# A change to a kernel

A Trainium2 kernel in raw Bass. Each change is traced through the code before it is run; then its result is given, and at the end why.

## The inputs

From the reference program:

~~~python
D_MODEL = 1024
BATCH = 1
SEQ = 512
DEPTH = 2
GRID_W = 64
CTX_LEN = 256
HEAD_DIM = 64
ROPE_THETA = 10000.0
Q_BLOCK = 128
RMS_EPS = 1e-6
H_A = 8
NOPE_A = 64
ROPE_A = 32
V_A = 64
Q_LORA = 384
KV_LORA = 256
H_B = 8
KV_B = 2
G_B = H_B // KV_B
AB_IN = Q_LORA + KV_LORA + ROPE_A + H_B * HEAD_DIM + 2 * KV_B * HEAD_DIM
AB_OUT = H_A * V_A + H_B * HEAD_DIM
H_C = 16
WIN_R = 8
WIN_C = 16
C_WIDTH = H_C * HEAD_DIM
N_GROUPS = 4
EXPERTS_PER_GROUP = 8
N_EXPERTS = N_GROUPS * EXPERTS_PER_GROUP
TOP_K = 2
D_EXPERT = 512
MOE_BLOCK = 128
N_EVEN = (DEPTH + 1) // 2
N_ODD = DEPTH // 2
RET_HEADS = 4
RET_HEAD_DIM = 128
RET_CHUNK = 128
DSA_HEADS = 8
DSA_HEAD_DIM = 64
DSA_PATTERNS = ((128, 1), (512, 4), (2048, 16))
DSA_BLOCK = 128
T5_BUCKETS = 32
T5_MAX_DIST = 2048
MLSTM_HEADS = 4
MLSTM_HEAD_DIM = 256
MLSTM_CHUNK = 128
MLSTM_CONV = 4
D_FF = 2816
FFN_CONV = 3
LN_EPS = 1e-5
DEEPNORM_ALPHA = (2.0 * DEPTH) ** 0.25
DEEPNORM_BETA = (8.0 * DEPTH) ** -0.25
N_ODD_2 = DEPTH // 2
def setup_inputs(seed=0):
    out = dict(first_inputs(seed))
    for name, value in second_inputs(seed + 1).items():
        if name != "x":
            out[name + "_2"] = value
    return out
def setup_inputs(seed=0):
    import zlib
    import numpy as np
    out = dict(_drawn_inputs(seed))
    spreads = {}
    factors = {'norm_mix': 2.919,
     'mla_q_norm': 5.634,
     'mla_kv_norm': 3.095,
     'gqa_q_norm': 6.619,
     'gqa_k_norm': 6.248,
     'na_rpb': 8.0,
     'moe_b_rg': 8.0,
     'moe_b_re': 4.073,
     'rel_bias_2': 6.45,
     'odd_conv_w_2': 5.348,
     'ffn_conv_b_2': 8.0}
    for name, (base, spread) in spreads.items():
        noise = np.random.default_rng([zlib.crc32(name.encode()), seed]).standard_normal(out[name].shape)
        drawn = base * np.exp(spread * noise) if base else spread * noise
        out[name] = __import__('jax').numpy.asarray(drawn.astype(out[name].dtype))
    for name, factor in factors.items():
        out[name] = (out[name] * factor).astype(out[name].dtype)
    return out
~~~

## The kernel

This version passes the check below. Parts that the changes do not touch are left out, as marked.

~~~python
import math
from contextlib import ExitStack
import numpy as np
import concourse.bass as bass
from concourse import mybir
F32 = mybir.dt.float32
F32R = mybir.dt.float32r
I32 = mybir.dt.int32
ACT = mybir.ActivationFunctionType
ALU = mybir.AluOpType
AX = mybir.AxisListType
PART = 128
BANK = 512
D = 1024
DC = D // PART
CTX, SEQ = 256, 512
TOK = CTX + SEQ
CTX_T, SEQ_T, TOK_T = CTX // PART, SEQ // PART, TOK // PART
LAT = slice(CTX, TOK)
DEPTH = 2
# ... lines 21 to 32 left out
RET_H, RET_D = 4, 128
# ... lines 34 to 36 left out
ML_H, ML_D, ML_CONV = 4, 256, 4
D_FF, FFN_CONV = 2816, 3
FC = D_FF // PART
ALPHA = (2.0 * DEPTH) ** 0.25
# ... lines 41 to 51 left out
    at = {}
    for b, entries in enumerate(PARAM_BLOCKS):
        r = 0
        for name, rows in entries:
# ... lines 56 to 77 left out
def shape_constants():
    k = {}
    k["ident"] = np.eye(PART, dtype=np.float32)
# ... lines 81 to 93 left out
    at, band = np.arange(3 * GRID_W - 1)[None, :], np.zeros((BAND_ROWS, 3 * GRID_W - 1), np.float32)
# ... lines 95 to 121 left out
    def __init__(self, n, src, dst, gain, bias, sums, size, gated=None):
        self.gated = gated
        self.n, self.src, self.dst, self.gain, self.bias, self.sums, self.inv_n = n, src, dst, gain, bias, sums, 1.0 / size
class Load:
    def __init__(self, slot, source, ring, after):
        self.slot, self.source, self.ring, self.after = slot, source, ring, after
class Ready:
    def __init__(self, ahead):
        self.ahead, self.ring, self.after = ahead, None, None
class Product:
    def __init__(self, operands, shape, take, load, engine, finish):
        self.operands, self.shape, self.take, self.load, self.engine, self.finish = operands, shape, take, load, engine, finish
# ... lines 134 to 144 left out
        self.eng, self.sem, self.n = eng, sem, 0
# ... lines 146 to 156 left out
    def sb(name, shape, dt=F32):
        return ctx.enter_context(nc.sbuf_tensor(f"{tag}_{name}", shape, dt))
    def ps(name, shape):
        return ctx.enter_context(nc.psum_tensor(f"{tag}_{name}", shape, F32))
    def sem(name):
        sems.append(nc.alloc_semaphore(f"{tag}_{name}"))
        return sems[-1]
    return sb, ps, sem
def load_stage(nc, A, K, P):
    with ExitStack() as ctx:
        sb, ps, sem = scope(nc, ctx, "load")
        tokens = sb("tokens", [PART, TOK_T, D])
        rows = sb("rows", [PART, len(PARAM_BLOCKS), PART])
        turned = [ps(f"turned{n}", [PART, 4, PART]) for n in range(4)]
        const_in, tokens_in, rows_in = sem("const_in"), sem("tokens_in"), sem("rows_in")
        turned_ready, act_done, dve_done = sem("turned_ready"), sem("act_done"), sem("dve_done")
# ... lines 173 to 177 left out
        def _(sp):
            nonlocal n_const
            for name, tile in (("ident", P.ident), ("ones", P.ones), ("half_ones", P.half_ones)):
# ... lines 181 to 198 left out
        def take(n):
            if n < TOK_T * 2:
                t, half = n // 2, n % 2
                return P.x[:, half * 4:half * 4 + 4, t * PART:(t + 1) * PART], turned[n % 4][:]
            b = n - TOK_T * 2
            return P.cols[:, b * PART:b * PART + used[b]], turned[n % 4][:, 0, 0:used[b]]
        last_param = n_turns - len(PARAM_BLOCKS)
        @block.scalar
        def _(act):
            nonlocal n_rows
            for b, entries in enumerate(PARAM_BLOCKS):
                r = 0
                for name, n in entries:
                    if name.startswith("gqa"):
                        for half in (0, HEAD):
                            act.dma_start(rows[r:r + 1, b, half:half + HEAD], A[name]).then_inc(rows_in, 16)
                            n_rows += 16
                    else:
                        act.dma_start(rows[r:r + n, b, :], vectors[name]).then_inc(rows_in, 16)
                        n_rows += 16
                    r += n
            for n in range(0, n_turns, 2):
                act.wait_ge(turned_ready, n + 1)
                out, got = take(n)
                nc.scalar.activation(out, got, ACT.Copy).then_inc(act_done, 1)
            act.wait_ge((act_done, dve_done)[last_param % 2], last_param // 2 + 1)
            for w, name in enumerate(("c", "c_ctx")):
                at = P.col[name]
                nc.scalar.activation(P.cond[:, :, w], P.cols[:, at:at + DC], ACT.Silu).then_inc(silu_done, 1)
        @block.tensor
        def _(pe):
            pe.wait_ge(const_in, n_const)
            pe.wait_ge(tokens_in, 32)
            for n in range(n_turns):
                if n >= 4:
                    pe.wait_ge((act_done, dve_done)[n % 2], (n - 4) // 2 + 1)
                if n < TOK_T * 2:
                    t, half = n // 2, n % 2
                    for c in range(4):
                        at = (half * 4 + c) * PART
                        last = nc.tensor.transpose(turned[n % 4][:, c, :], tokens[:, t, at:at + PART], P.ident[:])
                else:
                    b = n - TOK_T * 2
                    if b == 0:
                        pe.wait_ge(rows_in, n_rows)
                    last = nc.tensor.transpose(turned[n % 4][:, 0, 0:used[b]], rows[0:used[b], b, :],
                                               P.ident[0:used[b], 0:used[b]])
                last.then_inc(turned_ready, 1)
        @block.vector
        def _(dve):
            nc.vector.memset(P.eps[:, 0:1], RMS_EPS).then_inc(eps_set, 1)
            nc.vector.memset(P.eps[:, 1:2], LN_EPS).then_inc(eps_set, 1)
            nc.vector.memset(P.zero[:], 0.0).then_inc(eps_set, 1)
            for n in range(1, n_turns, 2):
                dve.wait_ge(turned_ready, n + 1)
                out, got = take(n)
                nc.vector.tensor_copy(out, got).then_inc(dve_done, 1)
def conditioning_stage(nc, A, P):
    SLABS = 6 * D // BANK
    SLOTS_IN = 4
    TURNS = SLABS // SLOTS_IN
# ... lines 260 to 271 stand in the diff
            for l in range(DEPTH):
                w = rows_of(A["w_ada"][l])
                if l == 0:
                    for s in range(SLOTS_IN):
                        sp.dma_start(slab[s][:], w[:, :, s * BANK:(s + 1) * BANK]).then_inc(slab_in[s], 16)
                with sp.Fori(1 if l == 0 else 0, TURNS) as i:
                    for s in range(SLOTS_IN):
                        sp.wait_ge(acc_ready, (i + l * TURNS) * SLOTS_IN + s + 1 - SLOTS_IN)
# ... lines 280 to 313 stand in the diff
                    gain = P.cols[:, at:at + DC].unsqueeze(2).to_broadcast([PART, DC, 2])
                    nc.vector.scalar_tensor_tensor(P.scale[:, l, n, :, :], P.mod[:, l, sc * DC:(sc + 1) * DC, :], 1.0, gain,
                                                   ALU.add, ALU.mult).then_inc(scaled, 1)
            at = P.col["gqa_q_norm"]
            nc.vector.tensor_scalar(P.gq_gain[:], P.cols[:, at:at + 1], HEAD ** -0.5, None, ALU.mult).then_inc(scaled, 1)
def norm_stage(nc, P, tag, jobs, eps, center=False, ahead=None):
    C = max(len(j.src) for j in jobs)
    with ExitStack() as ctx:
        sb, ps, sem = scope(nc, ctx, tag)
        n_sq = 2 if C < DC else 1
        squares = [sb(f"squares{n}", [PART, C, BANK]) for n in range(n_sq)]
        root = [sb(f"root{n}", [PART, BANK]) for n in range(2)]
        total = [ps(f"total{n}", [PART, BANK]) for n in range(2)]
        mean = [ps(f"mean{n}", [PART, BANK]) for n in range(2)]
        squared, summed, rooted, inverted = sem("squared"), sem("summed"), sem("rooted"), sem("inverted")
        scaled, mean_ready, centered, shifted = sem("scaled"), sem("mean_ready"), sem("centered"), sem("shifted")
        gated = sem("gated")
        block = ctx.enter_context(nc.Block())
        first = np.cumsum([0] + [len(j.src) for j in jobs]).tolist()
        if ahead is not None:
            @block.sync
            def _(sp):
                ahead.start(sp)
        @block.scalar
        def _(act):
            for n, j in enumerate(jobs):
                if n >= n_sq:
                    act.wait_ge(summed, n - n_sq + 1)
                for c, src in enumerate(j.src):
                    if center:
                        act.wait_ge(centered, first[n] + c + 1)
                    nc.scalar.activation(squares[n % n_sq][:, c, 0:j.n], j.dst[c] if center else src, ACT.Square).then_inc(squared, 1)
                act.wait_ge(summed, n + 1)
                if n >= 2:
                    act.wait_ge(scaled, first[n - 1])
                nc.scalar.activation(root[n % 2][:, 0:j.n], total[n % 2][:, 0:j.n], ACT.Sqrt, scale=j.inv_n,
                                     bias=P.eps[:, eps:eps + 1]).then_inc(rooted, 1)
                if j.bias is not None:
                    for c, dst in enumerate(j.dst):
                        act.wait_ge(scaled, first[n] + c + 1)
                        nc.scalar.activation(dst, dst, ACT.Identity, bias=j.bias[c]).then_inc(shifted, 1)
        @block.tensor
        def _(pe):
            for n, j in enumerate(jobs):
                if center:
                    if n >= 2:
                        pe.wait_ge(centered, first[n - 1])
                    for c, src in enumerate(j.src):
                        last = nc.tensor.matmul(mean[n % 2][:, 0:j.n], j.sums[:], src, start=c == 0, stop=c == len(j.src) - 1)
                    last.then_inc(mean_ready, 1)
                if n >= 2:
                    pe.wait_ge(rooted, n - 1)
                for c in range(len(j.src)):
                    pe.wait_ge(squared, first[n] + c + 1)
# ... lines 368 to 371 left out
        def _(dve):
            for n, j in enumerate(jobs):
                if center:
                    dve.wait_ge(mean_ready, n + 1)
                    for c, src in enumerate(j.src):
                        nc.vector.scalar_tensor_tensor(j.dst[c], mean[n % 2][:, 0:j.n], -j.inv_n, src, ALU.mult, ALU.add).then_inc(centered, 1)
# ... lines 378 to 380 left out
                if center:
                    dve.wait_ge(squared, first[n + 1])
                for c, src in enumerate(j.src):
                    nc.vector.scalar_tensor_tensor(j.dst[c], j.dst[c] if center else src, j.gain[c], root[n % 2][:, 0:j.n],
                                                   ALU.mult, ALU.mult).then_inc(scaled, 1)
                if j.gated is not None:
                    dve.wait_ge(scaled, first[n + 1])
                    for c, (gate, dst) in enumerate(zip(*j.gated)):
                        nc.vector.tensor_tensor(dst, j.dst[c], gate, ALU.mult).then_inc(gated, 1)
def modulate_jobs(P, l, which, spans):
    return [NormJob(
# ... lines 392 to 395 left out
        bias=[P.mod[:, l, 3 * which * DC + c, w:w + 1] for c in range(DC)],
        sums=P.ones, size=D,
# ... lines 398 to 400 left out
HALF_SLAB = BANK // 2
def raw_slab(P, n):
    return P.ahead[:].rearrange("p (s a) (b n) -> p s (a b) n", s=2, n=HALF_SLAB)[:, n % 2]
class SplitProduct:
    def __init__(self, slab, operands, shape, take, engine=None, finish=None):
        self.slab, self.operands, self.shape, self.take, self.engine, self.finish = slab, operands, shape, take, engine, finish
def split_stage(nc, P, tag, x, slabs, products, first, engines=("act", "dve"), banks=8):
    n_x = x.shape[-1]
    with ExitStack() as ctx:
        sb, ps, sem = scope(nc, ctx, tag)
        x_hi, x_lo = (sb(f"x_{part}", [PART, DC, n_x], F32R) for part in ("hi", "lo"))
        w_hi, w_lo = ([sb(f"w_{part}{n}", [PART, DC, HALF_SLAB], F32R) for n in range(2)] for part in ("hi", "lo"))
        bank = [ps(f"bank{b}", [PART, BANK]) for b in range(banks)]
# ... lines 414 to 420 left out
        starts = [min(n for n, p in enumerate(products) if p.slab == h) for h in range(len(slabs))] + [len(products)]
# ... lines 422 to 428 left out
        def result(n):
            rows, cols = products[n].shape
            return bank[n % banks][0:rows, 0:cols]
        @block.tensor
        def _(pe):
            for n, p in enumerate(products):
                if n == starts[p.slab]:
                    pe.wait_ge(w_split, p.slab + 1)
# ... lines 437 to 439 left out
                w, x_parts = (w_hi[p.slab % 2], w_lo[p.slab % 2]), (x_hi, x_lo)
# ... lines 441 to 448 left out
        def _(dve):
            V = nc.vector
            link = Link(dve, step)
            def split(h):
                if h < 2:
                    first.wait(dve)
# ... lines 455 to 466 left out
            for n, p in enumerate(products):
                if n == starts[p.slab] and p.slab + 1 < len(slabs):
                    split(p.slab + 1)
# ... lines 470 to 472 left out
        if "act" in engines:
            @block.scalar
            def _(act):
                for n, p in enumerate(products):
# ... lines 477 to 479 left out
                    if p.finish is not None:
# ... lines 481 to 484 left out
def feature_slab(nc, products, slab, dst, spans, scale=None, func=None):
    for j in range(HALF_SLAB // PART):
        for t in spans:
            out = dst(j)[:, t]
            products.append(SplitProduct(
                slab, lambda w, x, j=j, t=t: [(w[:, c, j * PART:(j + 1) * PART], x[:, c, t]) for c in range(DC)],
                (PART, t.stop - t.start), activated(nc, out, func) if func else copy_to(nc, out, scale), "act" if func else None))
def token_slab(nc, products, slab, dst, tiles):
    for t in range(tiles):
        products.append(SplitProduct(
            slab, lambda w, x, t=t: [(x[:, c, t * PART:(t + 1) * PART], w[:, c, :]) for c in range(DC)],
            (PART, HALF_SLAB), copy_to(nc, dst(t))))
def product_stage(nc, P, tag, loads, products, engines=("act", "dve"), banks=8, ahead=None):
    with ExitStack() as ctx:
        sb, ps, sem = scope(nc, ctx, tag)
        bank = [ps(f"bank{b}", [PART, BANK]) for b in range(banks)]
        rings = sorted({ld.ring for ld in loads if ld.ring is not None})
# ... lines 502 to 512 left out
        def _(sp):
            if ahead is not None:
                ahead.start(sp)
            for ld in loads:
                if ld.ring is None:
                    continue
                if ld.after is not None:
                    sp.wait_ge(ready, ld.after + 1)
                sp.dma_start(ld.slot, ld.source).then_inc(loaded[ld.ring], 16)
        def result(n):
            p = products[n]
            p0, rows, cols = p.shape
            return bank[n % banks][p0:p0 + rows, 0:cols]
        @block.tensor
        def _(pe):
            have = -1
            for n, p in enumerate(products):
                if have < p.load:
                    for ld in loads[have + 1:p.load + 1]:
                        if ld.ring is None:
# ... lines 533 to 544 left out
        if "act" in engines:
            @block.scalar
            def _(act):
                for n, p in enumerate(products):
# ... lines 549 to 551 left out
                    if p.finish is not None:
# ... lines 553 to 562 left out
def copy_to(nc, dst, scale=None):
    def take(engine, result, link):
        if engine == "act":
            return nc.scalar.activation(dst, result, ACT.Copy, scale=1.0 if scale is None else scale)
        if scale is None:
# ... lines 568 to 574 left out
def add_scaled(nc, x, gate):
    def take(engine, result, link):
        return nc.vector.scalar_tensor_tensor(x, result, gate, x, ALU.mult, ALU.add)
    return take
def add_deep(nc, x):
    def take(engine, result, link):
        return nc.vector.scalar_tensor_tensor(x, x, ALPHA, result, ALU.mult, ALU.add)
# ... lines 582 to 584 left out
def product(operands, shape, take, load=0, engine=None, finish=None):
    return Product(operands, shape, take, load, engine, finish)
def wide(t):
    return [slice(0, CTX), slice(CTX, TOK)] if t == TOK else [LAT]
def rows_of(w):
    return w.rearrange("(c p) n -> p c n", p=PART)
def rope_stage(nc, P, tag, K, items, spread=None, also=None):
    with ExitStack() as ctx:
        sb, ps, sem = scope(nc, ctx, tag)
# ... lines 594 to 596 left out
        turned = [ps(f"turned{n}", [PART, BANK]) for n in range(2)]
# ... lines 598 to 602 left out
        def _(sp):
# ... lines 604 to 607 left out
            if also is not None:
                also(sp)
        @block.tensor
        def _(pe):
            pe.wait_ge(tables_in, 32 * len(kinds))
            for n, (x, p0, rows, kind) in enumerate(items):
                if n >= 2:
                    pe.wait_ge(rotated, n - 1)
                nc.tensor.matmul(turned[n % 2][p0:p0 + rows, :], swap["swap_" + kind][p0:p0 + rows, p0:p0 + rows], x,
                                 start=True, stop=True).then_inc(swapped, 1)
        @block.vector
        def _(dve):
            dve.wait_ge(tables_in, 32 * len(kinds))
            for n, (x, p0, rows, kind) in enumerate(items):
                r = slice(p0, p0 + rows)
# ... lines 623 to 625 left out
                nc.vector.tensor_tensor(by_sin[n % 2][r, :], turned[n % 2][r, :], sin, ALU.mult).then_inc(parts, 1)
                dve.wait_ge(parts, 2 * n + 2)
                nc.vector.tensor_tensor(x, by_cos[n % 2][r, :], by_sin[n % 2][r, :], ALU.add).then_inc(rotated, 1)
        if spread:
            @block.scalar
            def _(act):
                act.wait_ge(rotated, len(items))
                for src, dst in spread:
                    nc.scalar.activation(dst, src, ACT.Copy).then_inc(copied, 1)
class HeadPairs:
    def __init__(self, rows, halves, pairs, sources, keys, out, bias=None):
        self.rows, self.halves, self.pairs, self.sources, self.keys, self.out, self.bias = rows, halves, pairs, sources, keys, out, bias
        self.before = 0
        self.q = None
    def own(self, s):
        return slice(s * HEAD, (s + 1) * HEAD) if self.halves else slice(0, self.rows)
def each_turn(eng, runs, body):
    for r, run in enumerate(runs):
        end = run.pairs - 1
        before = (runs[r - 1], runs[r - 1].pairs - 1) if r else None
        behind = (runs[r + 1], 0) if r + 1 < len(runs) else None
        body((run, 0), before, (run, 1) if end else behind)
        if end > 1:
            with eng.Fori(1, end) as i:
# ... lines 650 to 652 left out
def attention_stage(nc, P, tag, runs, tiles, n_keys, ahead=None):
# ... lines 654 to 657 left out
    RESULT, TURNED = slice(0, HEAD), slice(PART, 2 * PART)
    biased = runs[0].bias is not None
    for r in range(1, len(runs)):
        runs[r].before = runs[r - 1].before + runs[r - 1].pairs
    if biased:
        per_tile = [len(runs[0].bias(0, u // NT, u % NT)) for u in range(U)]
        bias_steps = [sum(per_tile[:u + 1]) for u in range(U)]
    with ExitStack() as ctx:
        sb, ps, sem = scope(nc, ctx, tag)
        for r, run in enumerate(runs):
            run.q = [sb(f"q{r}{s}", [run.rows, n_q]) for s in range(2)]
        cleared = sem("cleared")
        v = [sb(f"v{s}", [PART, KC, HEAD]) for s in range(2)]
        lifted = [sb(f"lifted{n}", [PART, n_keys]) for n in range(2)] if biased else None
# ... lines 672 to 678 left out
        turned = ps("turned", [PART, 2 * BANK])
# ... lines 680 to 683 left out
        turned_ready, turned_taken = sem("turned_ready"), sem("turned_taken")
# ... lines 685 to 688 left out
        def tile_of(u, turn, before, behind):
            of = before if u < 0 else behind if u >= U else turn
            return None if of is None else (*of, u % U)
# ... lines 692 to 694 left out
        def _(sp):
# ... lines 696 to 703 left out
            for r, run in enumerate(runs):
                if r == 0:
                    for s in range(2):
                        stage_head(run, 0, s)
                    if ahead is not None:
# ... lines 709 to 711 left out
                if run.pairs > 1:
                    with sp.Fori(1, run.pairs) as i:
                        stage_pair(run, i)
        @block.tensor
        def _(pe):
            pe.sem_inc(turned_ready, TURNED0)
            pe.sem_inc(mixed_ready, MIXED0)
            pe.sem_inc(out_ready, OUT_READY0)
# ... lines 720 to 730 left out
            def turn(run, i, u):
# ... lines 732 to 734 left out
                for c in range(tiles[u % NT][1] // PART):
                    last = nc.tensor.transpose(turned[:, c * PART:(c + 1) * PART], raised[u % 2][:, c * PART:(c + 1) * PART], P.ident[:])
                last.then_inc(turned_ready, 1)
# ... lines 738 to 747 left out
            def turn_result(run, i, u):
                if u >= NT:
                    pe.wait_ge(divided, number(run, i, u) + 1 + DIVIDED0)
                    nc.tensor.transpose(mixed[u % 2][:, TURNED], heads[u - NT][:], P.ident[:]).then_inc(out_ready, 1)
            def body(turn_now, before, behind):
# ... lines 753 to 761 left out
                if behind is None:
# ... lines 763 to 765 left out
            pe.wait_ge(cleared, 2 * len(runs))
# ... lines 767 to 770 left out
        def _(act):
            act.sem_inc(exp_ready, EXP0)
            act.sem_inc(turned_taken, 1)
            act.sem_inc(out_taken, OUT_TAKEN0)
            if not biased:
                act.sem_inc(scores_free, 2)
            def exponent(run, i, u):
                n, keys = number(run, i, u), tiles[u % NT][1]
                act.wait_ge(top_ready, n + 1)
                act.wait_ge(turned_ready, n - 1 + TURNED0)
                src = lifted[u % 2] if biased else scores[u % 2]
                nc.scalar.activation(raised[u % 2][:, 0:keys], src[:, 0:keys], ACT.Exp, bias=top[:, u % 2:u % 2 + 1],
                                     accum_out=mass[:, u % 2:u % 2 + 1]).then_inc(exp_ready, 1)
                if not biased:
                    act.wait_ge(exp_ready, n + 1 + EXP0)
                    act.sem_inc(scores_free, 1)
            def copy_turned(run, i, u):
                n, keys = number(run, i, u), tiles[u % NT][1]
                act.wait_ge(turned_ready, n + 1 + TURNED0)
                act.wait_ge(mixed_ready, n - 1 + MIXED0)
                nc.scalar.activation(raised_t[u % 2][:, 0:keys // PART, :], turned[:, 0:keys].rearrange("p (c q) -> p c q", q=PART),
                                     ACT.Copy).then_inc(turned_taken, 1)
            def take_result(run, i, u):
                if u >= NT:
                    act.wait_ge(out_ready, (i + run.before) * NT + u - NT + 1 + OUT_READY0)
                    nc.scalar.activation(run.out(i, tiles[u - NT][0]), mixed[u % 2][:, TURNED], ACT.Copy).then_inc(out_taken, 1)
# ... lines 797 to 811 left out
        def _(dve):
            dve.sem_inc(divided, DIVIDED0)
            if biased:
                dve.sem_inc(scores_free, 2)
            def find_top(run, i, u):
# ... lines 817 to 820 left out
                if biased:
                    dve.wait_ge(exp_ready, n - 1 + EXP0)
                    src = lifted[u % 2]
                    for at, w, table in run.bias(i, s, t):
# ... lines 825 to 827 left out
                        elif len(table.shape) == 3:
                            r = table.shape[1]
                            nc.vector.tensor_tensor(dst.rearrange("p (r c) -> p r c", r=r), raw.rearrange("p (r c) -> p r c", r=r),
                                                    table, ALU.add).then_inc(biased_ready, 1)
                        else:
                            nc.vector.tensor_tensor(dst, raw, table, ALU.add).then_inc(biased_ready, 1)
                    dve.wait_ge(biased_ready, (i + run.before) * bias_steps[U - 1] + bias_steps[u])
                    dve.sem_inc(scores_free, 1)
# ... lines 836 to 858 left out
            for run in runs:
                for s in range(2):
                    if run.halves:
                        nc.vector.memset(run.q[s][run.own(1 - s), :], 0.0).then_inc(cleared, 1)
                    else:
                        dve.sem_inc(cleared, 1)
# ... lines 865 to 869 left out
        sb, _, _ = scope(nc, ctx, "l0")
# ... lines 871 to 955 left out
        tiles = [(t * PART, CTX if t < CTX_T else TOK) for t in range(TOK_T)]
        P.o = P.h
# ... lines 958 to 970 left out
def ab_out_slabs(P, w):
    rows_a, rows_b = H_A * V_A, w[H_A * V_A:].rearrange("(k h e) n -> k e h n", k=KV_B, e=HEAD)
    def pieces(n):
        slot, cols = raw_slab(P, n), slice(n * HALF_SLAB, (n + 1) * HALF_SLAB)
# ... lines 975 to 977 left out
def out_stage(nc, P, tag, slabs, o, spans, take, first):
    products = []
    for j in range(DC):
        slab, at = divmod(j * PART, HALF_SLAB)
# ... lines 982 to 984 left out
    split_stage(nc, P, tag, o, slabs, products, first, engines=("dve",))
# ... lines 986 to 988 left out
def expert_stage(nc, A, K, P, l, first_tok):
# ... lines 990 to 995 left out
    with ExitStack() as ctx:
        sb, _, sem = scope(nc, ctx, tag)
# ... lines 998 to 1010 left out
        def route():
            with ExitStack() as ctx:
# ... lines 1013 to 1015 left out
                earlier, count, token = sb("earlier", [PART, PART]), sb("count", [PART, PART]), sb("token", [PART, TOK_T])
                ROWS = 4
                h_rows = P.ahead[:].rearrange("p (n a) b -> p n (a b)", n=ROWS)
                turned = [ps(f"turned{n}", [PART, D]) for n in range(2)]
# ... lines 1020 to 1028 left out
                before = sb("before", [PART, NT + 1, N_EXPERTS])
# ... lines 1030 to 1047 left out
                consts_in, turned_ready, rows_act = sem("consts_in"), sem("turned_ready"), sem("rows_act")
# ... lines 1049 to 1056 left out
                def _(sp):
                    sp.dma_start(w_route[:, :, 0:N_GROUPS], rows_of(A["moe_w_rg"][l])).then_inc(consts_in, 16)
                    sp.dma_start(w_route[:, :, N_GROUPS:], rows_of(A["moe_w_re"][l])).then_inc(consts_in, 16)
                    sp.dma_start(b_route[:, 0:N_GROUPS], A["moe_b_rg"][l:l + 1, :].to_broadcast([PART, N_GROUPS])).then_inc(consts_in, 16)
                    sp.dma_start(b_route[:, N_GROUPS:], A["moe_b_re"][l:l + 1, :].to_broadcast([PART, N_EXPERTS])).then_inc(consts_in, 16)
# ... lines 1062 to 1064 left out
                    for t in range(NT):
                        sp.wait_ge(rows_act, 2 * t + 2)
# ... lines 1067 to 1074 left out
                def _(pe):
                    def turn(t):
                        at = first_tok + t * PART
                        if t >= 2:
                            pe.wait_ge(rows_act, 2 * t - 2)
                        for c in range(DC):
                            last = nc.tensor.transpose(turned[t % 2][:, c * PART:(c + 1) * PART], P.h[:, c, at:at + PART], P.ident[:])
                        last.then_inc(turned_ready, 1)
# ... lines 1083 to 1115 left out
                def _(act):
                    for t in range(NT):
                        act.wait_ge(turned_ready, t + 1)
                        if t >= ROWS:
                            act.wait_ge(rows_out[t % ROWS], 16 * (t // ROWS))
                        for half in range(2):
                            at = slice(half * BANK, (half + 1) * BANK)
                            nc.scalar.activation(h_rows[:, t % ROWS, at], turned[t % 2][:, at], ACT.Copy).then_inc(rows_act, 1)
# ... lines 1124 to 1128 left out
                def _(dve):
# ... lines 1130 to 1157 left out
                    V.tensor_tensor(either[:], chosen[:, 0], chosen[:, 1], ALU.add).then_inc(chosen_ready, 1)
# ... lines 1159 to 1183 left out
                    dve.sem_inc(placed, 1)
# ... lines 1185 to 1207 left out
        def blocks_run():
            with ExitStack() as ctx:
# ... lines 1210 to 1224 left out
                turned_ready, feats_act, feats_dve = sem("turned_ready"), sem("feats_act"), sem("feats_dve")
# ... lines 1226 to 1247 left out
                def extra_weights(sp, i):
                    e = nc.sync.value_load(extra_expert[0:1, bass.ds(i, 1)], min_val=0, max_val=N_EXPERTS - 1)
                    for w, src in ((w_gate, "moe_w_gate"), (w_up, "moe_w_up")):
                        sp.dma_start(w[0][:], A[src][l, bass.ds(e, 1)].rearrange("a (p c) n -> p (a c) n", c=DC)).then_inc(x_weights, 16)
                    sp.dma_start(w_down[0][:], A["moe_w_down"][l, bass.ds(e, 1)].rearrange("a (c p) n -> p (a c) n", p=PART)).then_inc(x_weights, 16)
                with ExitStack() as main:
# ... lines 1254 to 1268 left out
                    def _(pool):
                        for s in range(2):
                            nc.gpsimd.tensor_copy(token_now[s][:], slot_token[:, s:s + 1]).then_inc(index_ready, 1)
                            pool.wait_ge(index_ready, s + 1)
                            nc.gpsimd.indirect_dma_start(rows_in[s][:], None, P.h_dram[0:n_tok, :],
                                                         bass.IndirectOffsetOnAxis(ap=token_now[s][:], axis=0)).then_inc(gathered[s], 16)
                        with pool.Fori(0, PAIRS) as i:
                            for s in range(2):
                                pool.wait_ge(turned_ready, i * 2 + s + 1)
                                nc.gpsimd.tensor_copy(token_now[s][:], slot_token[:, bass.ds(i * 2 + s + 2, 1)]).then_inc(index_ready, 1)
                                pool.wait_ge(index_ready, i * 2 + s + 3)
                                pool.sem_inc(index_seen, 1)
                                nc.gpsimd.indirect_dma_start(rows_in[s][:], None, P.h_dram[0:n_tok, :],
                                                             bass.IndirectOffsetOnAxis(ap=token_now[s][:], axis=0)).then_inc(gathered[s], 16)
# ... lines 1283 to 1285 left out
                    def _(pe):
                        pe.wait_ge(gathered[0], 16)
                        turn_rows(0).then_inc(turned_ready, 1)
                        with pe.Fori(0, PAIRS) as i:
                            for s in range(2):
# ... lines 1291 to 1297 left out
                                turn_rows(1 - s).then_inc(turned_ready, 1)
# ... lines 1299 to 1304 left out
                    def _(act):
                        act.sem_inc(result_act, 1)
                        for s in range(2):
                            act.sem_inc(stored[s], 16)
                        act.wait_ge(turned_ready, 1)
                        nc.scalar.activation(feats[0][:, 0:HALF, :], turned_lo, ACT.Copy).then_inc(feats_act, 1)
                        with act.Fori(0, PAIRS) as i:
                            for s in range(2):
# ... lines 1313 to 1315 left out
                                act.wait_ge(turned_ready, e + 2)
                                nc.scalar.activation(feats[1 - s][:, 0:HALF, :], turned_lo, ACT.Copy).then_inc(feats_act, 1)
                                act.wait_ge(result_ready, e + 1)
                                act.wait_ge(stored[s], i * 16 + 16)
                                nc.scalar.activation(result[s][:, 0:BANK], result_ps[:, 0:BANK], ACT.Copy).then_inc(result_act, 1)
                                act.wait_ge(result_act, e + 2)
                                act.wait_ge(result_dve, e + 2)
                                act.dma_start(P.y_dram[bass.ds(e * SLOTS, SLOTS), :], result[s][:]).then_inc(stored[s], 16)
# ... lines 1324 to 1326 left out
                    def _(dve):
                        dve.sem_inc(result_dve, 1)
                        dve.wait_ge(turned_ready, 1)
                        nc.vector.tensor_copy(feats[0][:, HALF:DC, :], turned_hi).then_inc(feats_dve, 1)
                        with dve.Fori(0, PAIRS) as i:
                            for s in range(2):
# ... lines 1333 to 1336 left out
                                dve.wait_ge(turned_ready, e + 2)
# ... lines 1338 to 1340 left out
                                nc.vector.tensor_copy(result[s][:, BANK:D], result_ps[:, BANK:D]).then_inc(result_dve, 1)
                with ExitStack() as extra:
                    sb, ps, sem = scope(nc, extra, tag + "x")
                    x_stored, x_gathered = sem("stored"), P.pool_sems[l][2]
                    x_index, x_turned, x_act, x_dve = sem("index"), sem("turned"), sem("act"), sem("dve")
# ... lines 1346 to 1366 left out
                    def _(pool):
                        def further(i):
                            pool.wait_ge(x_turned, i - 1)
                            nc.gpsimd.tensor_copy(token_now[0][:], slot_token[:, bass.ds(i + N_EXPERTS, 1)]).then_inc(x_index, 1)
                            pool.wait_ge(x_index, i)
                            pool.sem_inc(index_seen, 1)
                            nc.gpsimd.indirect_dma_start(rows_in[0][:], None, P.h_dram[0:n_tok, :],
                                                         bass.IndirectOffsetOnAxis(ap=token_now[0][:], axis=0)).then_inc(x_gathered, 16)
# ... lines 1375 to 1392 left out
                    def _(act):
                        def further(i):
                            act.wait_ge(x_turned, i)
                            nc.scalar.activation(feats[0][:, 0:HALF, :], turned_lo, ACT.Copy).then_inc(x_act, 1)
                        def finish(i):
# ... lines 1398 to 1400 left out
                            nc.scalar.activation(result[0][:, 0:BANK], result_ps[:, 0:BANK], ACT.Copy).then_inc(x_result_act, 1)
                            act.wait_ge(x_result_act, i + 1)
                            act.wait_ge(x_result_dve, i + 1)
                            act.dma_start(P.y_dram[bass.ds((i + N_EXPERTS) * SLOTS, SLOTS), :], result[0][:]).then_inc(x_stored, 16)
# ... lines 1405 to 1407 left out
                    def _(dve):
# ... lines 1409 to 1412 left out
                        def finish(i):
# ... lines 1414 to 1417 left out
                            nc.vector.tensor_copy(result[0][:, BANK:D], result_ps[:, BANK:D]).then_inc(x_result_dve, 1)
                        each_block(dve, nc.vector, further, finish)
        def combine():
            with ExitStack() as ctx:
# ... lines 1422 to 1426 left out
                turned = [ps(f"turned{n}", [PART, DC, PART]) for n in range(2)]
                picked_in = P.pool_sems[l][3:3 + NT]
                weighted, mixed_ready, turned_ready, added = sem("weighted"), sem("mixed_ready"), sem("turned_ready"), sem("added")
                block = ctx.enter_context(nc.Block())
                @block.gpsimd
                def _(pool):
                    for t in range(NT):
                        for j in range(2):
                            nc.gpsimd.indirect_dma_start(picked[t][j], None, P.y_dram[0:BLOCKS * SLOTS, :],
                                                         bass.IndirectOffsetOnAxis(ap=row_of[:, t, j:j + 1], axis=0)).then_inc(picked_in[t], 16)
                @block.scalar
                def _(act):
                    for t in range(NT):
                        act.wait_ge(picked_in[t], 32)
                        if t >= 2:
                            act.wait_ge(turned_ready, t - 1)
                        nc.scalar.activation(mixed[t % 2][:], picked[t][0], ACT.Copy, scale=weight[:, t, 0:1]).then_inc(weighted, 1)
                @block.tensor
                def _(pe):
                    for t in range(NT):
# ... lines 1447 to 1451 left out
                        last.then_inc(turned_ready, 1)
                @block.vector
                def _(dve):
                    def mix(t):
                        dve.wait_ge(weighted, t + 1)
                        nc.vector.scalar_tensor_tensor(mixed[t % 2][:], picked[t][1], weight[:, t, 1:2], mixed[t % 2][:],
                                                       ALU.mult, ALU.add).then_inc(mixed_ready, 1)
# ... lines 1459 to 1473 left out
def clear_rows(P, sp):
    cols = P.zero.shape[-1]
# ... lines 1476 to 1479 left out
def window_tables(nc, A, K, P, tag, rpb_cols, heads, table):
    H = heads.stop - heads.start
    J = REL_R - 1
    PER = 4
    with ExitStack() as ctx:
        sb, ps, sem = scope(nc, ctx, tag)
# ... lines 1486 to 1506 left out
        def _(dve):
            dve.wait_ge(consts_in, 32)
            for n in range(GRID_W // PER):
                dve.wait_ge(picked_ready, n + 1)
                cols = slice(n * PER, (n + 1) * PER)
                nc.vector.tensor_tensor(table[:, cols].rearrange("p c h j -> p c (h j)"), view(n).rearrange("p c h j -> p c (h j)"),
                                        outside[:, cols].unsqueeze(2).to_broadcast([PART, PER, H * J]), ALU.add).then_inc(taken, 1)
def neighbourhood_mixer(nc, A, K, P, q, first, ahead):
    with ExitStack() as ctx:
        sb, _, _ = scope(nc, ctx, "na")
# ... lines 1517 to 1532 left out
        with ExitStack() as low:
# ... lines 1534 to 1536 left out
            turned = [ps(f"turned{odd}", [PART, BANK]) for odd in range(2)]
            raw_in, cleared, turned_ready, taken = sem("raw_in"), sem("cleared"), sem("turned_ready"), sem("taken")
# ... lines 1539 to 1559 left out
        tiles = [(t * PART, TOK) for t in range(SEQ_T)]
# ... lines 1561 to 1585 left out
    at = P.col["norm_final"]
# ... lines 1587 to 1591 left out
def retention_stage(nc, K, P, q, k, v, y):
    with ExitStack() as ctx:
        sb, ps, sem = scope(nc, ctx, "ret")
# ... lines 1595 to 1597 left out
        acc = [ps(f"acc{n}", [PART, BANK]) for n in range(2)]
        decay_in, scores_ready, weighted_ready, acc_ready, taken = (
# ... lines 1600 to 1639 left out
def distance_tables(nc, A, K, P, table):
    SPAN = SEQ + PART
    with ExitStack() as ctx:
        sb, ps, sem = scope(nc, ctx, "dist")
        by_bucket, seen = sb("by_bucket", [PART, SPAN]), sb("seen", [PART, SEQ])
        bias, bias_wide = sb("bias", [PART, DSA_H]), sb("bias_wide", [PART, DSA_H, PART])
        rows = [sb(f"rows{n}", [PART, SPAN]) for n in range(2)]
        acc = [ps(f"acc{n}", [PART, 2, BANK]) for n in range(2)]
        ins, widened, acc_ready, rows_ready, added = (sem(n) for n in ("ins", "widened", "acc_ready", "rows_ready", "added"))
        out = [sem(f"out{n}") for n in range(2)]
        back, cleared = sem("back"), sem("cleared")
# ... lines 1651 to 1687 left out
def even_mixer(nc, A, K, P, first, ahead):
    with ExitStack() as ctx:
        sb, _, _ = scope(nc, ctx, "even")
# ... lines 1691 to 1696 left out
        PER = RET_H * RET_D // HALF_SLAB
# ... lines 1698 to 1728 left out
def convolved(nc, P, c, n_chunks, y):
    def tap(back):
        at = P.col["odd_conv_w_2"] + (ML_CONV - 1 - back) * n_chunks + c
        return P.cols[:, at:at + 1]
    def take(engine, result, link):
        ins = nc.vector.tensor_scalar(y, result, tap(0), None, ALU.mult)
        for back in range(1, ML_CONV):
            link(ins)
            ins = nc.vector.scalar_tensor_tensor(y[:, back:], result[:, 0:SEQ - back], tap(back), y[:, back:], ALU.mult, ALU.add)
        return ins
    return take
def memory_gates(nc, A, K, P, raw_i, raw_f, key_log, minus_top, floor):
    with ExitStack() as ctx:
        sb, ps, sem = scope(nc, ctx, "gates")
        bias_i, bias_f = sb("bias_i", [ML_H, 1]), sb("bias_f", [ML_H, 1])
        row = sb("row", [ML_H, ML_H, PART])
# ... lines 1745 to 1747 left out
        turned = ps("turned", [PART, SEQ_T, ML_H])
        ins, step, tail_ready, tail_done, gates_ready = (sem(n) for n in ("ins", "step", "tail_ready", "tail_done", "gates_ready"))
        turned_ready, spread_ready, taken_top, taken_floor, taken_u = (
            sem(n) for n in ("turned_ready", "spread_ready", "taken_top", "taken_floor", "taken_u"))
# ... lines 1752 to 1801 left out
def memory_stage(nc, K, P, q, k, v, gate_o, key_log, minus_top, floor, ahead):
    DCH = ML_D // PART
    with ExitStack() as ctx:
        sb, ps, sem = scope(nc, ctx, "mem")
# ... lines 1806 to 1812 left out
        acc = [[ps(f"acc{n}{e}", [PART, BANK]) for e in range(DCH + 1)] for n in range(2)]
        future_in, masked_ready, decay_ready, scores_ready = sem("future_in"), sem("masked_ready"), sem("decay_ready"), sem("scores_ready")
        weighted_ready, acc_ready, step, done = sem("weighted_ready"), sem("acc_ready"), sem("step"), sem("done")
# ... lines 1816 to 1886 left out
        sb, _, _ = scope(nc, ctx, "odd")
# ... lines 1888 to 1921 left out
def ffn_stage(nc, A, P, l, first):
    tag = f"ffn{l}"
    PAIRS = FC // 2
    RING = 4
    with ExitStack() as ctx:
        sb, _, sem = scope(nc, ctx, tag)
# ... lines 1928 to 1933 left out
        with ExitStack() as up:
# ... lines 1935 to 1942 left out
            acc_ready, conv_step, silu_ready, hidden_ready = sem("acc_ready"), sem("conv_step"), sem("silu_ready"), sem("hidden_ready")
# ... lines 1944 to 2015 left out
        with ExitStack() as last:
            sb, ps, sem = scope(nc, last, tag + "d")
            TURNS = (FC - 2) // RING
            acc = [ps(f"acc{c}", [PART, BANK]) for c in range(DC)]
# ... lines 2020 to 2067 left out
def store_stage(nc, P, out):
    with ExitStack() as ctx:
        sb, ps, sem = scope(nc, ctx, "store")
        rows = [sb(f"rows{n}", [PART, D]) for n in range(2)]
        turned = [[ps(f"turned{n}{half}", [PART, BANK]) for half in range(2)] for n in range(2)]
        turned_ready, act_done, dve_done = sem("turned_ready"), sem("act_done"), sem("dve_done")
# ... lines 2074 to 2117 left out
        sem = ctx.enter_context(nc.semaphore("dbg"))
# ... lines 2119 to 2126 left out
def build(nc, A, K, out):
    with ExitStack() as ctx:
        sb, _, _ = scope(nc, ctx, "all")
        P = Place(col=param_columns())
        P.x = sb("x", [PART, DC, TOK])
        P.h = sb("h", [PART, DC, TOK])
        P.cols = sb("cols", [PART, len(PARAM_BLOCKS) * PART])
        P.cond = sb("cond", [PART, DC, 2])
        P.mod = sb("mod", [PART, DEPTH, 6 * DC, 2])
        P.scale = sb("scale", [PART, DEPTH, 2, DC, 2])
        P.gq_gain = sb("gq_gain", [PART, 1])
        P.eps = sb("eps", [PART, 2])
        P.ident, P.ones, P.half_ones = (sb(n, [PART, PART]) for n in ("ident", "ones", "half_ones"))
        P.ahead = sb("ahead", [PART, DC, BANK])
        P.ahead_in, P.ahead_loads = nc.alloc_semaphore("ahead_in"), 0
        P.zero, P.rows_cleared = sb("zero", [PART, 128]), nc.alloc_semaphore("rows_cleared")
        P.h_dram = nc.dram_tensor("h_rows", [TOK, D], F32, kind="Internal").ap()
        P.t_dram = nc.dram_tensor("t_rows", [DSA_H, PART * (SEQ + PART)], F32, kind="Internal").ap()
        P.y_dram = nc.dram_tensor("y_rows", [BLOCKS_MAX * SLOTS, D], F32, kind="Internal").ap()
        P.pool_sems = [[nc.alloc_semaphore(f"pool{l}_{n}") for n in range(3 + TOK_T)] for l in range(DEPTH)]
        both = [(slice(0, CTX), 1), (LAT, 0)]
        try:
# ... lines 2149 to 2162 left out
            first, coming = coming, ahead(slabs)
# ... lines 2164 to 2172 left out
            with ExitStack() as layer:
# ... lines 2174 to 2176 left out
                first, coming = coming, ahead(slabs)
# ... lines 2178 to 2187 left out
            for l, (mixer, w_in, w_out) in enumerate(mixers):
                slabs = half_slabs(P, w_out)
                first, coming = coming, ahead(slabs)
# ... lines 2191 to 2217 left out
~~~

## The check

Each version is built for the chip and then run in the instruction-level simulator with its race detector on. The run must end, and the outputs must be finite and agree with the reference within bounds. A version can fail by a data race, a semaphore race, a deadlock, NaN or inf, wrong values, a read of memory that it has not written, or a refusal by the build. The simulator fills memory that was never written with NaN and refuses most reads of bytes that still belong to an earlier tile.

## Change 1, to the kernel above

~~~diff
--- before.py
+++ after.py
@@ -260,12 +260,14 @@
     with ExitStack() as ctx:
         sb, ps, sem = scope(nc, ctx, "ada")
         slab = [sb(f"slab{s}", [PART, DC, BANK]) for s in range(SLOTS_IN)]
-        rows = sb("rows", [2, DEPTH, 6 * D])
-        acc = [ps(f"acc{s}", [2, BANK]) for s in range(SLOTS_IN)]
-        turned = [ps(f"turned{l}", [PART, BANK])[:, 0:12 * DC].rearrange("p (c w) -> p c w", w=2) for l in range(DEPTH)]
+        PER = BANK // PART
+        sides = [slice(0, 2), slice(PART // 2, PART // 2 + 2)]
+        rows = [sb(f"rows{s}", [PART, BANK]) for s in range(SLOTS_IN)]
+        acc = [ps(f"acc{s}", [PART, BANK]) for s in range(SLOTS_IN)]
+        turned = [ps(f"turned{s}", [PART, BANK])[:, 0:2 * PER].rearrange("p (c w) -> p c w", w=2) for s in range(SLOTS_IN)]
         slab_in = [sem(f"slab_in{s}") for s in range(SLOTS_IN)]
-        acc_ready, acc_taken, turned_ready, biased, scaled = (
-            sem(n) for n in ("acc_ready", "acc_taken", "turned_ready", "biased", "scaled"))
+        acc_ready, rows_act, rows_dve, turned_ready, biased, scaled = (
+            sem(n) for n in ("acc_ready", "rows_act", "rows_dve", "turned_ready", "biased", "scaled"))
         block = ctx.enter_context(nc.Block())
         @block.sync
         def _(sp):
@@ -280,34 +282,49 @@
                         sp.dma_start(slab[s][:], w[:, :, bass.ds((i * SLOTS_IN + s) * BANK, BANK)]).then_inc(slab_in[s], 16)
         @block.tensor
         def _(pe):
+            pe.sem_inc(turned_ready, SLOTS_IN)
             for l in range(DEPTH):
                 with pe.Fori(0, TURNS) as i:
                     for s in range(SLOTS_IN):
+                        n = (i + l * TURNS) * SLOTS_IN + s
                         pe.wait_ge(slab_in[s], (i + l * TURNS) * 16 + 16)
-                        pe.wait_ge(acc_taken, (i + l * TURNS) * SLOTS_IN + s + 1)
                         for c in range(DC):
-                            last = nc.tensor.matmul(acc[s][:], P.cond[:, c, :], slab[s][:, c, :], start=c == 0, stop=c == DC - 1)
+                            last = nc.tensor.matmul(acc[s][sides[c % 2], :], P.cond[:, c, :], slab[s][:, c, :], start=c < 2, stop=c >= DC - 2)
                         last.then_inc(acc_ready, 1)
-                pe.wait_ge(acc_taken, (l + 1) * SLABS + SLOTS_IN)
-                for c in range(6 * DC):
-                    last = nc.tensor.transpose(turned[l][:, c, :], rows[:, l, c * PART:(c + 1) * PART], P.ident[0:2, 0:2])
-                last.then_inc(turned_ready, 1)
+                        pe.wait_ge(rows_act, n + 1)
+                        pe.wait_ge(rows_dve, n + 1)
+                        pe.wait_ge(biased, n + 1)
+                        for c in range(PER):
+                            for side in sides:
+                                last = nc.tensor.matmul(turned[s][:, c, :], rows[s][side, c * PART:(c + 1) * PART], P.ident[side, side],
+                                                        start=side is sides[0], stop=side is sides[1])
+                        last.then_inc(turned_ready, 1)
         @block.scalar
         def _(act):
-            act.sem_inc(acc_taken, SLOTS_IN)
             for l in range(DEPTH):
                 with act.Fori(0, TURNS) as i:
                     for s in range(SLOTS_IN):
-                        act.wait_ge(acc_ready, (i + l * TURNS) * SLOTS_IN + s + 1)
-                        nc.scalar.activation(rows[:, l, bass.ds((i * SLOTS_IN + s) * BANK, BANK)], acc[s][:], ACT.Copy).then_inc(acc_taken, 1)
+                        n = (i + l * TURNS) * SLOTS_IN + s
+                        act.wait_ge(acc_ready, n + 1)
+                        act.wait_ge(turned_ready, n + 1)
+                        nc.scalar.activation(rows[s][sides[0], :], acc[s][sides[0], :], ACT.Copy).then_inc(rows_act, 1)
         @block.vector
         def _(dve):
+            dve.sem_inc(biased, SLOTS_IN)
             for l in range(DEPTH):
                 at = P.col["b_ada"] + l * 6 * DC
-                dve.wait_ge(turned_ready, l + 1)
-                nc.vector.tensor_tensor(P.mod[:, l], turned[l], P.cols[:, at:at + 6 * DC].unsqueeze(2).to_broadcast([PART, 6 * DC, 2]),
-                                        ALU.add).then_inc(biased, 1)
-            dve.wait_ge(biased, DEPTH)
+                with dve.Fori(0, TURNS) as i:
+                    for s in range(SLOTS_IN):
+                        n = (i + l * TURNS) * SLOTS_IN + s
+                        dve.wait_ge(acc_ready, n + 1)
+                        dve.wait_ge(turned_ready, n + 1)
+                        nc.vector.tensor_copy(rows[s][sides[1], :], acc[s][sides[1], :]).then_inc(rows_dve, 1)
+                        dve.wait_ge(turned_ready, n + 1 + SLOTS_IN)
+                        first = (i * SLOTS_IN + s) * PER
+                        nc.vector.tensor_tensor(P.mod[:, l, bass.ds(first, PER), :], turned[s],
+                                                P.cols[:, bass.ds(first + at, PER)].unsqueeze(2).to_broadcast([PART, PER, 2]),
+                                                ALU.add).then_inc(biased, 1)
+            dve.wait_ge(biased, DEPTH * SLABS + SLOTS_IN)
             for l in range(DEPTH):
                 for n, (name, sc) in enumerate((("norm_mix", 1), ("norm_ffn", 4))):
                     at = P.col[name] + l * DC
~~~

### Trace

1. The diff, hunk by hunk.
- Hunk 1: `rows` becomes four SBUF tiles [128, 512]; `acc` four PSUM banks [128, 512]; `turned` four banks viewed [128, 4, 2]; `PER` = 4; `sides` = partitions 0:2 and 64:66; `acc_taken` is replaced by `rows_act` and `rows_dve`.
- Hunk 2, PE: `turned_ready` starts at 4; even and odd `c` accumulate on separate sides; the transposes become pairs of matmuls into `turned[s][:, c, :]`, inside the loop.
- Hunk 2, ScalarE: copies side 0 of `acc[s]` to `rows[s]`.
- Hunk 2, VectorE: `biased` starts at 4; copies side 1; adds the bias per slab at register offsets; the final wait is `DEPTH * SLABS + SLOTS_IN`.

2. Constants and space. SLABS = 6144/512 = 12, TURNS = 3, n runs 0 to 23. PSUM: 4 `acc` + 4 `turned` = 8 banks of 2 KiB, exactly the 16 KiB a partition has. `rows` shrinks from 48 KiB to 8 KiB per partition.

3. Accumulation flags in `acc[s]`. `start=c < 2`: c=0 starts partitions 0:2, c=1 starts partitions 64:66. Does the second start wipe the first group's bits? The Trainium skill, "PSUM — Partial Sum Buffer", states that a first matmul clears bits for the bank only on the quadrants it writes, and that groups in different quadrants are independent. Quadrants 0 and 2 differ, so c=0,2,4,6 and c=1,3,5,7 sum separately. Both use K=128 from partition 0 and differ only in column tile; the output starts at 0 or 64, both legal positions.

4. ScalarE and VectorE read `acc[s]` together. Both wait on `acc_ready >= n + 1`, which the last matmul (c=7) raises; matmuls complete in program order, so c=6 is done too. ScalarE reads quadrant 0, VectorE quadrant 2, of one bank. The same page gives different quadrants of one bank as running clean. Only partitions 0:2 and 64:66 are read, and all 512 columns of those were written.

5. Reuse of `acc[s]`. The old `pe.wait_ge(acc_taken, ...)` is removed. Slab n+4 rewrites `acc[s]`. At slab n the PE already passed `rows_act >= n + 1` and `rows_dve >= n + 1`, both raised by the copies themselves. For n=0 those values of 1 are passed before slab 4 begins, and for n=19 values of 20 before slab 23. The earlier waits cover the removed one.

6. Reuse of `rows[s]`. The copies of slab n wait `turned_ready >= n + 1`. The count is 4 plus finished turns, so value n+1 means turns 0 to n−4 are done. n=0: needs 1, met by the preset 4. n=4: needs 5, turn 0 done. n=23: needs 24, turn 19 done, the last reader of `rows[3]`. The preset and the increments all come from the PE queue, the preset first.

7. Reuse of `turned[s]`. PE waits `biased >= n + 1`: 4 plus finished adds, so adds 0 to n−4 are done. VectorE waits `turned_ready >= n + 1 + SLOTS_IN` before add n: n=0 needs 5, n=23 needs 28, and the count ends at 4 + 24 = 28. The final wait `biased >= 28` matches 4 + 24.

8. Any cycle? n=0: PE needs `slab_in[0]` at 16, raises `acc_ready` to 1; both copies run; PE turns, `turned_ready` = 5; VectorE adds, `biased` = 5, then goes to n=1. VectorE's add n needs only turn n, which needs copy n, issued earlier on that queue. The SP line waits `acc_ready >= n − 3` before reloading `slab[s]`; this is unchanged and still counts one per slab. No cycle appears.

9. Shapes and values of the turn. lhsT `rows[s][side, c*128:(c+1)*128]` is K=2, M=128; rhs `P.ident[side, side]` is K=2, N=2, and `ident[64:66, 64:66]` is a 2×2 identity starting at partition 64 like its lhsT. Output is [128, 2] fp32. For c=1, `start` clears the bits of the whole bank, but group c=0 is already closed and data stay. Columns 0 to 7 are written and exactly those are read. In order, the sum is side 0 plus side 1, the full contraction.

10. Indices of the add. `first = (i*4 + s)*4`: 0 for i=0,s=0; 20 for i=1,s=1; 44 for i=2,s=3, ending at 48 = 6·DC. `P.cols` runs from `at` to `at + 48`, the old range. One input lies in PSUM and one in SBUF, which is legal. The copy and the add are neighbours on VectorE and touch different tiles. Whether a `bass.ds` slice may be broadcast by `unsqueeze(2).to_broadcast` is builder behaviour; the Trainium skill does not say.

11. Which row tiles write `turned[s]`? In `for side in sides:` the first matmul has operands at partitions 0:2, the second at 64:66. The Trainium skill, "TensorE: Matmul & The Clock Gate", states that the row position follows the operands' start partition and that small-K matmuls in distinct row groups run concurrently, starting about 4 ns apart. So these are row tiles (0,0) and (64,0) of one tiling mode. Both write `turned[s][:, c, :]`: the same bank, all four quadrants, the same two columns.

12. What orders them? The waits `rows_act`, `rows_dve` and `biased` stand before the `c` loop. Among the eight matmuls there is no wait, and only `last.then_inc(turned_ready, 1)` carries an increment. Program-order start and completion, used in step 4, does not prevent overlap. The Trainium skill, "PSUM — Partial Sum Buffer", states that different row tiles cannot use one bank at once, that software must synchronise them, and that such writes raised the collision error at four or more columns and gave silently wrong sums at one or two. The old code took every transpose operand from partitions 0:2, one row tile. Here the pair at n=0, c=0 already puts two row tiles into bank `turned[0]` unsynchronised, and the pattern repeats 8 matmuls × 24 slabs.

13. Weighing. Space, flags, semaphore counts and indices close. The shared-bank read of step 4 closes by quadrant, with a small chance that a detector working by whole bank flags it, which gives the same class of failure. The fault of steps 11 and 12 is structural and is met at the first slab on every schedule. A simulator running matmuls one by one would compute right sums, so the outcome depends on the row-tile conflict being checked; a refusal at build is the lesser alternative. The forecast is a PSUM bank conflict between the two row tiles writing `turned[s]`, reported as a data race.

Verdict before the run: it fails with a data race (chance of passing: 25 in 100).

### Result

The version failed with a data race.

~~~text
PsumBankConflict: PSUM bank conflict (core 0): PE WRITE(ada_turned0) and the earlier PE WRITE(ada_turned0) both use PSUM bank 4, partitions 0-31, and nothing orders them: the earlier instruction is PE instruction #62 and engine PE is only synchronized with PE instructions through #61. PSUM collision: two Tensor Engine matmuls from different row tiles (stationary operands at SBUF partitions 0 and 64, tiling mode 32x128) write the same PSUM bank quadrant (partitions 0-127 and 0-127) without ordering. The PE array runs different row tiles of one tiling mode concurrently; on trn2 this is NRT error 1004 (PSUM_COLLISION) at 4 or more fp32 columns per matmul and silently wrong sums at 1-2 columns.
Prior Instruction I-350 :  PE Matmult wait:S[ada_biased]>=R[PE_tmp_345] out=[dt.float32@ada_turned0_set:[[512, 128], [1, 2]]] in=[dt.float32@all_ident_set:[[128, 2], [1, 2]], dt.float32@ada_rows0_set:[[512, 2], [1, 128]]] start_tensor_calc=True stop_tensor_calc=False tile_size=(32, 128) tile_position=(0, 0) 
Current Instruction I-351 :  PE Matmult out=[dt.float32@ada_turned0_set:[[512, 128], [1, 2]]] in=[dt.float32@all_ident_set+8256:[[128, 2], [1, 2]], dt.float32@ada_rows0_set+32768:[[512, 2], [1, 128]]] start_tensor_calc=False stop_tensor_calc=True tile_size=(32, 128) tile_position=(64, 0) 
~~~

## Trying a fix

Steps 11 and 12: I-350 and I-351 are the `c = 0` pair, at tile positions (0, 0) and (64, 0), both writing `ada_turned0` in bank 4. All eight banks are taken, so the repair reads `rows` over all 128 partitions, zeroed first: one row tile.

~~~diff
--- before.py
+++ after.py
@@ -283,4 +283,5 @@
         @block.tensor
         def _(pe):
+            pe.wait_ge(biased, SLOTS_IN)
             pe.sem_inc(turned_ready, SLOTS_IN)
             for l in range(DEPTH):
@@ -297,5 +298,5 @@
                         for c in range(PER):
                             for side in sides:
-                                last = nc.tensor.matmul(turned[s][:, c, :], rows[s][side, c * PART:(c + 1) * PART], P.ident[side, side],
+                                last = nc.tensor.matmul(turned[s][:, c, :], rows[s][:, c * PART:(c + 1) * PART], P.ident[:, side],
                                                         start=side is sides[0], stop=side is sides[1])
                         last.then_inc(turned_ready, 1)
@@ -311,5 +312,6 @@
         @block.vector
         def _(dve):
-            dve.sem_inc(biased, SLOTS_IN)
+            for s in range(SLOTS_IN):
+                nc.vector.memset(rows[s][:], 0.0).then_inc(biased, 1)
             for l in range(DEPTH):
                 at = P.col["b_ada"] + l * 6 * DC
~~~

Both matmuls of a pair now use K = 128 from partition 0, so they share one row tile; the columns of `P.ident[:, side]` still pick each side, and zeros replace unwritten rows. The four memsets give `biased` its old 4. PE waits for them before presetting `turned_ready`, which gates both copies, so nothing overtakes a memset. No space is added. The risk left is a later fault hidden behind the first stop, in the register-indexed add or the reuse counts. Chance of passing: 85 in 100.

The patched version passed the check.

The run confirms that with operands over all 128 partitions the row-tile conflict is gone and the sums stay right; the patched version was not run on a chip. The patch cures the fault. It gives up the overlap of a pair's two row tiles, and keeps the column-side split, the two-engine copies and the eight turning matmuls per slab. The memsets and the widened operands were tested only together.

## Why change 1 failed

The deciding rule comes from the Trainium skill, "PSUM — Partial Sum Buffer": different row tiles cannot use one bank at the same time, and software must synchronise them. It gives silently wrong sums at 1-2 columns. These matmuls write 2 columns, so a chip would be harmed, likely without an error status (not run). Before the change the transposes took operands from partitions 0:2 alone, one row tile, so queue order was enough.

The trace in hindsight. Steps 11 and 12 decided it and hold. The result settles the doubts of step 13: the checker does test row-tile conflicts, and the build did not refuse. The patched version keeps the two-engine read of `acc[s]` on quadrants 0 and 2 and the `bass.ds` broadcast. So the checker accepts the access that step 4 cleared and step 13 doubted, and the builder accepts the form left open in step 10.

To carry over. When a change makes matmuls or transposes take operands that start at different SBUF partitions, list the row tile of each and check that no two row tiles of one tiling mode write the same PSUM bank quadrant without ordering, such as a semaphore wait, between them. Program order on the PE does not keep them apart.
